# A change to a kernel

A Trainium2 kernel in Tile. Each change is traced through the code before it is run; then its result is given, and at the end why.

## The inputs

From the reference program:

~~~python
D_MODEL = 1024
BATCH = 1
SEQ = 512
DEPTH = 1
GRID_W = 64
CTX_LEN = 256
N_HEADS = 4
D_KEY = D_MODEL // 2
D_VAL = D_MODEL
HEAD_K = D_KEY // N_HEADS
HEAD_V = D_VAL // N_HEADS
DECAY_RANK = 16
DECAY_TAU = 16.0
CHUNK = 64
D_CONV = D_MODEL
CONV_W = 3
D_FF = ((-(-8 * D_MODEL // 3)) + 255) // 256 * 256
EPS = 1e-6
IN_SPLITS = (D_KEY, D_KEY, D_VAL, D_VAL, 2 * DECAY_RANK, D_CONV, D_CONV, D_CONV, D_MODEL, D_MODEL)
N_IN = sum(IN_SPLITS)
kernel_name = "hybrid_gla_shortconv_dit_block"
_drawn_inputs = setup_inputs
def setup_inputs(seed: int = 0) -> dict:
    key = jax.random.key(seed)
    ks = jax.random.split(key, 20)
    nrm = lambda k, shape, s: jax.random.normal(k, shape, jnp.float32) * s
    return {
        "x": nrm(ks[0], (BATCH, SEQ, D_MODEL), 1.0),
        "c": nrm(ks[1], (BATCH, D_MODEL), 1.0),
        "ctx": nrm(ks[2], (BATCH, CTX_LEN, D_MODEL), 1.0),
        "c_ctx": nrm(ks[3], (D_MODEL,), 1.0),
        "w_ada": nrm(ks[4], (DEPTH, D_MODEL, 6 * D_MODEL), 0.5 * D_MODEL ** -0.5),
        "b_ada": nrm(ks[5], (DEPTH, 6 * D_MODEL), 0.01),
        "g_mix": 1.0 + nrm(ks[6], (DEPTH, D_MODEL), 0.02),
        "w_in": nrm(ks[7], (DEPTH, D_MODEL, N_IN), D_MODEL ** -0.5),
        "w_dec_up": nrm(ks[8], (DEPTH, 2, DECAY_RANK, D_KEY), DECAY_RANK ** -0.5),
        "b_dec": nrm(ks[9], (DEPTH, 2, D_KEY), 0.1),
        "g_head": 1.0 + nrm(ks[10], (DEPTH, HEAD_V), 0.02),
        "w_gla_out": nrm(ks[11], (DEPTH, D_VAL, D_MODEL), D_VAL ** -0.5),
        "w_conv": nrm(ks[12], (DEPTH, CONV_W, D_CONV), CONV_W ** -0.5),
        "w_conv_out": nrm(ks[13], (DEPTH, D_CONV, D_MODEL), D_CONV ** -0.5),
        "w_mix_out": nrm(ks[14], (DEPTH, D_MODEL, D_MODEL), D_MODEL ** -0.5),
        "g_ffn": 1.0 + nrm(ks[15], (DEPTH, D_MODEL), 0.02),
        "w_ffn_in": nrm(ks[16], (DEPTH, D_MODEL, 2 * D_FF), D_MODEL ** -0.5),
        "w_ffn_out": nrm(ks[17], (DEPTH, D_FF, D_MODEL), D_FF ** -0.5),
        "g_final": 1.0 + nrm(ks[18], (D_MODEL,), 0.02),
    }
def setup_inputs(seed=0):
    import zlib
    import numpy as np
    out = dict(_drawn_inputs(seed))
    spreads = {}
    factors = {'ctx': 14.554,
     'c_ctx': 22.611,
     'b_ada': 4.45,
     'g_mix': 6.622,
     'w_dec_up': 3.214,
     'b_dec': 64.0,
     'g_head': 176.717,
     'g_ffn': 64.0,
     'g_final': 23.818}
    for name, (base, spread) in spreads.items():
        noise = np.random.default_rng([zlib.crc32(name.encode()), seed]).standard_normal(out[name].shape)
        drawn = base * np.exp(spread * noise) if base else spread * noise
        out[name] = __import__('jax').numpy.asarray(drawn.astype(out[name].dtype))
    for name, factor in factors.items():
        out[name] = (out[name] * factor).astype(out[name].dtype)
    return out
~~~

## The kernel

This version passes the check below.

~~~python
from contextlib import ExitStack
import concourse.bass as bass
import concourse.tile as tile
from concourse import mybir
from concourse._compat import with_exitstack
from concourse.masks import make_identity
F32 = mybir.dt.float32
F32R = mybir.dt.float32r
BF16 = mybir.dt.bfloat16
U8 = mybir.dt.uint8
AF = mybir.ActivationFunctionType
ALU = mybir.AluOpType
PSUM = bass.MemoryType.PSUM
P = 128
D = 1024
KT = D // P
T = 512
TC = 256
NT = T // P
NC_ = TC // P
H = 4
HV = 256
CH = 64
DFF = 2816
FT = DFF // P
EPS = 1e-6
INV_TAU = 1.0 / 16.0
QSCALE = 128.0 ** -0.5
CQ, CK, CV, CG, CD = 0, 512, 1024, 2048, 3072
CCB, CCC, CCH, CGA, CGB = 3104, 4128, 5152, 6176, 7200
R_C, R_CC, R_GM, R_GF, R_BA, R_GH, R_BD, R_WC, R_N = 0, 8, 16, 24, 32, 80, 82, 90, 114
@with_exitstack
def hybrid_block(ctx: ExitStack, tc: tile.TileContext, x, c, ctxt, c_ctx, w_ada, b_ada, g_mix, w_in,
                 w_dec_up, b_dec, g_head, w_gla_out, w_conv, w_conv_out, w_mix_out, g_ffn,
                 w_ffn_in, w_ffn_out, g_final, out):
    nc = tc.nc
    x, ctxt, out = x[0], ctxt[0], out[0]
    w_ada, w_in, w_gla_out, w_conv_out, w_mix_out = (w[0] for w in (w_ada, w_in, w_gla_out, w_conv_out, w_mix_out))
    w_ffn_in, w_ffn_out = w_ffn_in[0], w_ffn_out[0]
    cst = ctx.enter_context(tc.tile_pool(name="cst", bufs=1))
    wp = ctx.enter_context(tc.tile_pool(name="wp", bufs=3))
    up = ctx.enter_context(tc.tile_pool(name="up", bufs=1))
    sm = ctx.enter_context(tc.tile_pool(name="sm", bufs=4))
    ps = ctx.enter_context(tc.tile_pool(name="ps", bufs=8, space=PSUM))
    NU = 34
    NX = 49
    def u2(name, dt=F32, shape=(P, 512)):
        return up.tile(list(shape), dt, tag="u2", name=name, bufs=NU)
    def ux(name, dt=F32, shape=(P, 512)):
        return ep.tile(list(shape), dt, tag="ux", name=name, bufs=NX)
    def bank(name, shape=(P, 512)):
        return ps.tile(list(shape), F32, tag="ps", name=name, bufs=3)
    def gbank(name, shape=(P, 512)):
        return ps.tile(list(shape), F32, tag="pg", name=name, bufs=5)
    def f32(ap):
        return ap.bitcast(F32)
    def split(src, hi, lo):
        nc.scalar.copy(hi, src)
        nc.vector.tensor_sub(lo, src, f32(hi))
    def raw_unit(src, name):
        a, b = src.shape[0] // P, src.shape[1]
        r = wp.tile([P, a, b], F32, tag="raw", name=f"r_{name}", bufs=4)
        nc.sync.dma_start(r, src.rearrange("(a p) b -> p a b", p=P))
        return r
    def split_raw(r, name):
        shp = list(r.shape)
        hi = wp.tile(shp, F32R, tag="whi", name=f"h_{name}", bufs=3)
        lo = wp.tile(shp, F32R, tag="wlo", name=f"l_{name}", bufs=3)
        split(r, hi, lo)
        return hi, lo
    class Slab:
        def __init__(self, w, c0, n, name, k0=0, k1=KT):
            per = 1024 // n
            self.u = []
            for k in range(k0, k1, per):
                e = min(k + per, k1)
                hl = split_raw(raw_unit(w[k * P:e * P, c0:c0 + n], f"{name}_{k}"), f"{name}_{k}")
                self.u += [(hl, i) for i in range(e - k)]
            self.k0 = k0
        def at(self, k, cs):
            (hi, lo), i = self.u[k - self.k0]
            return hi[:, i, cs], lo[:, i, cs]
    def mm3(o, a, b, start, stop):
        nc.tensor.matmul(o, a[0], b[0], start=start, stop=False)
        nc.tensor.matmul(o, a[0], b[1], start=False, stop=False)
        nc.tensor.matmul(o, a[1], b[0], start=False, stop=stop)
    ident = cst.tile([P, P], F32, name="ident")
    make_identity(nc, ident)
    ones = cst.tile([P, P], F32, name="ones")
    nc.vector.memset(ones, 1.0)
    eps = cst.tile([P, 1], F32, name="eps")
    nc.vector.memset(eps, EPS)
    smask = cst.tile([P, TC + T], BF16, name="smask")
    nc.vector.memset(smask, 1.0)
    nc.vector.memset(smask.rearrange("p (n c) -> p n c", c=CH)[:, :, 0:1], 0.0)
    zeros = cst.tile([P, T], BF16, name="zeros")
    nc.vector.memset(zeros, 0.0)
    masks = []
    for d in range(2):
        m = u2(f"m{d}")
        s = 1 if d == 0 else -1
        nc.gpsimd.memset(m, 1.0)
        nc.gpsimd.affine_select(out=m[:, :P], in_=m[:, :P], compare_op=ALU.is_ge, fill=0.0, base=0,
                                pattern=[[s, P]], channel_multiplier=-s)
        mk = cst.tile([P, NT, P], U8, name=f"mask{d}")
        for s_ in range(NT):
            nc.vector.tensor_copy(mk[:, s_, :], m[:, :P])
        masks.append(mk)
    vrow = u2("vrow")
    for r0, src in ((R_C, c), (R_CC, c_ctx.unsqueeze(0)), (R_GM, g_mix), (R_GF, g_ffn), (R_BA, b_ada), (R_GH, g_head)):
        n = src.shape[1] // P
        nc.sync.dma_start(vrow[r0:r0 + n, :P], src.rearrange("o (r f) -> (o r) f", f=P))
    nc.sync.dma_start(vrow[R_BD:R_BD + 8, :P], b_dec[0].rearrange("d (r f) -> (d r) f", f=P))
    nc.sync.dma_start(vrow[R_WC:R_WC + 24, :P], w_conv[0].rearrange("d (r f) -> (d r) f", f=P))
    vps = bank("vps")
    nc.tensor.transpose(vps[:, :R_N], vrow[:R_N, :P], ident[:R_N, :R_N])
    vec = cst.tile([P, R_N], F32, name="vec")
    nc.vector.tensor_copy(vec, vps[:, :R_N])
    c2 = cst.tile([P, 16], F32, name="c2")
    nc.scalar.activation(c2, vec[:, R_C:R_C + 16], AF.Silu)
    c2v = c2.rearrange("p (s k) -> p k s", s=2)
    def rstd_of(ss, n, width, name):
        r = sm.tile([P, n], F32, tag=f"rs{n}", name=f"rs_{name}")
        nc.scalar.activation(r, ss, AF.Ln, bias=eps, scale=1.0 / width)
        nc.scalar.activation(r, r, AF.Exp, scale=-0.5)
        return r
    hp = tc.alloc_tile_pool(name="hp", bufs=1)
    xsT = hp.tile([P, KT, T], F32, name="xsT")
    xcT = hp.tile([P, KT, TC], F32, name="xcT")
    for i in range(NT + NC_):
        src, dst, j = (x, xsT, i) if i < NT else (ctxt, xcT, i - NT)
        xt = raw_unit(src[j * P:(j + 1) * P, :], f"x{i}")[:, 0, :]
        junk = wp.tile([P, D], F32, tag="whi", name=f"junk{i}", bufs=3)
        ss = sm.tile([P, 1], F32, tag="ss", name=f"ss{i}")
        nc.scalar.activation(junk, xt, AF.Square, accum_out=ss)
        r = rstd_of(ss, 1, D, f"x{i}")
        xs = wp.tile([P, D], F32, tag="wlo", name=f"xs{i}", bufs=3)
        nc.vector.tensor_scalar_mul(xs, xt, r)
        for hh_ in range(2):
            tp = gbank(f"xtp{i}_{hh_}", (P, 4, P))
            for k in range(4):
                nc.tensor.transpose(tp[:, k, :], xs[:, (hh_ * 4 + k) * P:(hh_ * 4 + k + 1) * P], ident)
            nc.any.tensor_copy(dst[:, hh_ * 4:hh_ * 4 + 4, j * P:(j + 1) * P], tp)
    modT = cst.tile([P, 16, 2], F32, name="modT")
    for s_ in range(8):
        row = gbank(f"ada{s_}")
        for q in range(2):
            r = raw_unit(w_ada[q * 512:(q + 1) * 512, s_ * 256:(s_ + 1) * 256], f"wa{s_}_{q}")
            for k in range(4):
                nc.tensor.matmul(row[0:2, :256], c2v[:, q * 4 + k, :], r[:, k, :],
                                 start=(q + k == 0), stop=(q == 1 and k == 3))
        rsb = sm.tile([2, 256], F32, tag="adar", name=f"adar{s_}", bufs=2)
        nc.vector.tensor_copy(rsb, row[0:2, :256])
        cp = gbank(f"adac{s_}")
        for k in range(2):
            nc.tensor.transpose(cp[:, 2 * k:2 * k + 2], rsb[:, k * P:(k + 1) * P], ident[0:2, 0:2])
        nc.vector.tensor_tensor(modT[:, 2 * s_:2 * s_ + 2, :], cp[:, 0:4].rearrange("p (f s) -> p f s", s=2),
                                vec[:, R_BA + 2 * s_:R_BA + 2 * s_ + 2].unsqueeze(2).broadcast_to([P, 2, 2]), ALU.add)
    gs = cst.tile([P, KT, 2], F32, name="gs")
    nc.vector.scalar_tensor_tensor(gs, modT[:, KT:2 * KT, :], 1.0,
                                   vec[:, R_GM:R_GM + KT].unsqueeze(2).broadcast_to([P, KT, 2]), ALU.add, ALU.mult)
    h, hc = [], []
    for k in range(KT):
        tmp = u2(f"ht{k}")
        nc.vector.tensor_scalar(tmp, xsT[:, k, :], gs[:, k, 0:1], modT[:, k, 0:1], ALU.mult, ALU.add)
        hi, lo = u2(f"hh{k}", F32R), u2(f"hl{k}", F32R)
        split(tmp, hi, lo)
        h.append((hi, lo))
        if k % 2 == 0:
            tmp = u2(f"hct{k}", F32, (P, 2, TC))
            hi, lo = u2(f"hch{k}", F32R, (P, 2, TC)), u2(f"hcl{k}", F32R, (P, 2, TC))
            for m in range(2):
                nc.vector.tensor_scalar(tmp[:, m, :], xcT[:, k + m, :], gs[:, k + m, 1:2], modT[:, k + m, 1:2],
                                        ALU.mult, ALU.add)
            split(tmp, hi, lo)
            hc += [(hi[:, m, :], lo[:, m, :]) for m in range(2)]
    hp.release()
    def proj(slab, j, name, rhs=None, lo=0, n=T, o=None):
        rhs = rhs or h
        o = bank(name) if o is None else o
        for k in range(KT):
            mm3(o[:, lo:lo + n], slab.at(k, slice(j * P, (j + 1) * P)),
                (rhs[k][0][:, lo:lo + n], rhs[k][1][:, lo:lo + n]), k == 0, k == KT - 1)
        return o
    wdu = cst.tile([P, 512], F32R, name="wdu")
    wraw = u2("wraw")
    whi_ = u2("wdhi", F32R)
    for d in range(2):
        for r in range(4):
            nc.sync.dma_start(wraw[d * 64 + r * 16:d * 64 + r * 16 + 16, :], w_dec_up[0, d])
    nc.vector.tensor_copy(whi_, wraw)
    for d in range(2):
        a = d * 64
        nc.vector.tensor_copy(wdu[a:a + 32, :], f32(whi_)[a:a + 32, :])
        nc.vector.tensor_sub(wdu[a + 32:a + 64, :], wraw[a + 32:a + 64, :], f32(whi_)[a + 32:a + 64, :])
    ddT = cst.tile([P, TC + T], F32R, name="ddT")
    gp = tc.alloc_tile_pool(name="gp", bufs=1)
    og = []
    def g3(name, bufs, dt=F32, tag="g3"):
        return gp.tile([P, TC + T], dt, tag=tag, name=name, bufs=bufs)
    TP = []
    for d in range(2):
        t = gp.tile([P, NT, P], F32, name=f"TP{d}")
        nc.vector.memset(t, 0.0)
        TP.append(t)
    for hd in range(H):
        n = HV + 32 if hd == 0 else HV
        units = []
        per = 1024 // n
        for k in range(0, KT, per):
            e = min(k + per, KT)
            r = wp.tile([P, e - k, n], F32, tag="raw", name=f"r_v{hd}_{k}", bufs=4)
            nc.sync.dma_start(r[:, :, :HV], w_in[k * P:e * P, CV + hd * HV:CV + (hd + 1) * HV].rearrange("(a p) b -> p a b", p=P))
            if hd == 0:
                nc.sync.dma_start(r[:, :, HV:], w_in[k * P:e * P, CD:CD + 32].rearrange("(a p) b -> p a b", p=P))
            hi, lo = split_raw(r, f"v{hd}_{k}")
            units += [(hi[:, i, :], lo[:, i, :]) for i in range(e - k)]
        v = []
        for i in range(NC_ + NT):
            o = bank(f"v{hd}_{i}")
            for k in range(KT):
                a = hc[k] if i < NC_ else h[k]
                j = (i if i < NC_ else i - NC_) * P
                a = (a[0][:, j:j + P], a[1][:, j:j + P])
                mm3(o[:, :n], a, units[k], k == 0, k == KT - 1)
            hi = gp.tile([P, HV], F32R, tag="vhi", name=f"vh{hd}_{i}", bufs=12)
            lo = gp.tile([P, HV], F32R, tag="vlo", name=f"vl{hd}_{i}", bufs=12)
            split(o[:, :HV], hi, lo)
            v.append((hi, lo))
            if hd == 0:
                st = gp.tile([P, 2, 2, 2, 16], F32, tag="st", name=f"st{i}", bufs=2)
                ddr = o[:, HV:HV + 32].rearrange("p (d r) -> p d r", d=2)
                ddh = gp.tile([P, 2, 16], F32R, tag="ddh", name=f"ddh{i}", bufs=2)
                nc.vector.tensor_copy(ddh, ddr)
                for m in range(2):
                    nc.vector.tensor_copy(st[:, :, m, 0, :], f32(ddh))
                    nc.vector.tensor_sub(st[:, :, m, 1, :], ddr, f32(ddh))
                tp = bank(f"ddt{i}")
                nc.tensor.transpose(tp[:, :P], st.rearrange("p a b c d -> p (a b c d)"), ident)
                nc.vector.tensor_copy(ddT[:, i * P:(i + 1) * P], tp[:, :P])
        r = []
        for q in range(2):
            t = wp.tile([P, 4, 256], F32, tag="raw", name=f"r_kq{hd}_{q}", bufs=4)
            nc.sync.dma_start(t[:, :, 0:P], w_in[q * 512:(q + 1) * 512, CK + hd * P:CK + (hd + 1) * P].rearrange("(a p) b -> p a b", p=P))
            nc.sync.dma_start(t[:, :, P:], w_in[q * 512:(q + 1) * 512, CQ + hd * P:CQ + (hd + 1) * P].rearrange("(a p) b -> p a b", p=P))
            r.append(split_raw(t, f"kq{hd}_{q}"))
        kq = Slab.__new__(Slab)
        kq.u, kq.k0 = [(r[k // 4], k % 4) for k in range(KT)], 0
        kT = g3(f"kT{hd}", 2, tag="kT")
        o = proj(kq, 0, f"kc{hd}", rhs=hc, n=TC)
        nc.scalar.copy(kT[:, :TC], o[:, :TC])
        o = proj(kq, 0, f"kl{hd}")
        nc.scalar.copy(kT[:, TC:], o)
        o = proj(kq, 1, f"q{hd}")
        qT = gp.tile([P, T], F32, tag="qT", name=f"qT{hd}", bufs=2)
        nc.vector.tensor_scalar_mul(qT, o, QSCALE)
        gsl = Slab(w_in, CG + hd * HV, HV, f"g{hd}")
        sg = []
        for j in range(2):
            o = proj(gsl, j, f"g{hd}_{j}")
            t = gp.tile([P, T], F32, tag="sg", name=f"sg{hd}_{j}", bufs=4)
            nc.scalar.activation(t, o, AF.Silu)
            sg.append(t)
        oacc = []
        for i in range(2):
            oacc.append(gbank(f"o{hd}{i}", (P, 2, HV)))
            nc.tensor.matmul(oacc[i].rearrange("p s c -> p (s c)"), zeros[:, :P], zeros, start=True, stop=False)
        for d in range(2):
            bd = vec[:, R_BD + d * H + hd:R_BD + d * H + hd + 1]
            t1, la, b = g3(f"t1_{hd}{d}", 4), g3(f"la_{hd}{d}", 4), g3(f"b_{hd}{d}", 4)
            for (o0, n_) in ((0, TC), (TC, T)):
                z = gbank(f"z{hd}{d}{o0}")
                nc.tensor.matmul(z[:, :n_], wdu[d * 64:(d + 1) * 64, hd * P:(hd + 1) * P], ddT[d * 64:(d + 1) * 64, o0:o0 + n_],
                                 start=True, stop=True)
                nc.scalar.activation(t1[:, o0:o0 + n_], z[:, :n_], AF.Abs, bias=bd)
                nc.vector.tensor_scalar(la[:, o0:o0 + n_], z[:, :n_], bd, 0.0, ALU.add, ALU.min)
            nc.scalar.activation(t1, t1, AF.Exp, scale=-1.0)
            nc.scalar.activation(t1, t1, AF.Ln, bias=1.0)
            nc.vector.tensor_sub(la, la, t1)
            if d == 0:
                nc.vector.tensor_tensor_scan(b, smask, la, 0.0, ALU.mult, ALU.add)
                mid, last = CH // 2 - 1, CH - 1
                first_half, second_half = 0, 1
            else:
                nc.vector.tensor_tensor_scan(b[:, ::-1], smask, la[:, ::-1], 0.0, ALU.mult, ALU.add)
                mid, last = CH // 2, 0
                first_half, second_half = 1, 0
            bc = b.rearrange("p (n c) -> p n c", c=CH)
            NCH = (TC + T) // CH
            NLC = T // CH
            lat = bc[:, TC // CH:, :]
            X1 = gp.tile([P, NLC, CH], F32, tag="g2", name=f"X1_{hd}{d}", bufs=6)
            nc.vector.tensor_tensor(X1, lat, lat[:, :, mid:mid + 1].broadcast_to([P, NLC, CH]), ALU.subtract)
            k2 = g3(f"k2_{hd}{d}", 4)
            k2c = k2.rearrange("p (n c) -> p n c", c=CH)
            nc.vector.tensor_tensor(k2c, bc, bc[:, :, last:last + 1].broadcast_to([P, NCH, CH]), ALU.subtract)
            q1 = gp.tile([P, T], F32, tag="g2", name=f"q1_{hd}{d}", bufs=6)
            k1 = gp.tile([P, T], F32, tag="g2", name=f"k1_{hd}{d}", bufs=6)
            q2 = gp.tile([P, T], F32, tag="g2", name=f"q2_{hd}{d}", bufs=6)
            X1f = X1.rearrange("p n c -> p (n c)")
            nc.scalar.activation(q1, X1f, AF.Exp, scale=INV_TAU)
            nc.scalar.activation(k1, X1f, AF.Exp, scale=-INV_TAU)
            nc.scalar.activation(q2, b[:, TC:], AF.Exp, scale=INV_TAU)
            nc.scalar.activation(k2, k2, AF.Exp, scale=-INV_TAU)
            ed = sm.tile([P, NCH], F32, tag="ed", name=f"ed{hd}{d}")
            nc.scalar.activation(ed, bc[:, :, last], AF.Exp, scale=INV_TAU)
            nc.vector.tensor_mul(q1, q1, qT)
            nc.vector.tensor_mul(k1, k1, kT[:, TC:])
            nc.vector.tensor_mul(q2, q2, qT)
            nc.vector.tensor_mul(k2, k2, kT)
            F = gbank(f"F{hd}{d}", (P, NT, P))
            nc.tensor.matmul(F.rearrange("p s c -> p (s c)"), zeros[:, :P], zeros, start=True, stop=True)
            HC = CH // 2
            for s_ in range(NT):
                for c_ in range(2):
                    for hf in range(2):
                        ko = c_ * CH + hf * HC
                        q0, q1_ = (c_ * CH, (c_ + 1) * CH) if hf == first_half else (ko, ko + HC)
                        nc.tensor.matmul(F[ko:ko + HC, s_, q0:q1_], k1[:, s_ * P + ko:s_ * P + ko + HC],
                                         q1[:, s_ * P + q0:s_ * P + q1_], start=True, stop=True)
                ko, qo = first_half * CH, second_half * CH
                nc.tensor.matmul(F[ko:ko + CH, s_, qo:qo + CH], k2[:, TC + s_ * P + ko:TC + s_ * P + ko + CH],
                                 q2[:, s_ * P + qo:s_ * P + qo + CH], start=True, stop=True)
            nc.vector.copy_predicated(TP[d], masks[d], F)
            ed2 = ed.rearrange("p (s a) -> p s a", a=2)
            NS = NCH // 2
            q2p = q2.rearrange("p (s a c) -> p s a c", a=2, c=CH)
            k2p = k2.rearrange("p (s a c) -> p s a c", a=2, c=CH)
            nc.vector.tensor_tensor(q2p[:, :, second_half, :], q2p[:, :, second_half, :],
                                    ed2[:, NC_:, first_half:first_half + 1].broadcast_to([P, NT, CH]), ALU.mult)
            nc.vector.tensor_tensor(k2p[:, :, first_half, :], k2p[:, :, first_half, :],
                                    ed2[:, :, second_half:second_half + 1].broadcast_to([P, NS, CH]), ALU.mult)
            dec = sm.tile([P, NS], F32, tag="dec", name=f"dec{hd}{d}")
            nc.vector.tensor_tensor(dec, ed2[:, :, 0], ed2[:, :, 1], ALU.mult)
            qh = gp.tile([P, T], F32R, tag="qh", name=f"qh{hd}{d}", bufs=2)
            ql = gp.tile([P, T], F32R, tag="ql", name=f"ql{hd}{d}", bufs=2)
            split(q2, qh, ql)
            order = list(range(NS)) if d == 0 else [1, 0] + list(range(NS - 1, NC_ - 1, -1))
            S = None
            for idx, s_ in enumerate(order):
                if s_ >= NC_:
                    sh = gp.tile([P, HV], F32R, tag="Sh", name=f"Sh{hd}{d}{s_}", bufs=3)
                    sl_ = gp.tile([P, HV], F32R, tag="Sl", name=f"Sl{hd}{d}{s_}", bufs=3)
                    split(S, sh, sl_)
                    i = s_ - NC_
                    mm3(oacc[i // 2][:, i % 2, :], (qh[:, i * P:(i + 1) * P], ql[:, i * P:(i + 1) * P]), (sh, sl_), False, False)
                if idx == NS - 1:
                    break
                tp = gbank(f"kt{hd}{d}{s_}")
                nc.tensor.transpose(tp[:, :P], k2[:, s_ * P:(s_ + 1) * P], ident)
                kh = gp.tile([P, P], F32R, tag="kh", name=f"kh{hd}{d}{s_}", bufs=3)
                kl = gp.tile([P, P], F32R, tag="kl", name=f"kl{hd}{d}{s_}", bufs=3)
                split(tp[:, :P], kh, kl)
                kv = gbank(f"kv{hd}{d}{s_}")
                mm3(kv[:, :HV], (kh, kl), v[s_], True, True)
                Sn = gp.tile([P, HV], F32, tag="S", name=f"S{hd}{d}{s_}", bufs=4)
                if S is None:
                    nc.vector.tensor_copy(Sn, kv[:, :HV])
                else:
                    nc.vector.scalar_tensor_tensor(Sn, S, dec[:, s_:s_ + 1], kv[:, :HV], ALU.mult, ALU.add)
                S = Sn
        pf = gp.tile([P, T], F32, tag="g2", name=f"pf{hd}", bufs=6)
        ph = gp.tile([P, T], F32R, tag="ph", name=f"ph{hd}")
        pl = gp.tile([P, T], F32R, tag="pl", name=f"pl{hd}")
        nc.vector.tensor_add(pf, TP[0].rearrange("p s c -> p (s c)"), TP[1].rearrange("p s c -> p (s c)"))
        split(pf, ph, pl)
        ss = sm.tile([P, NT], F32, tag="sso", name=f"sso{hd}")
        ops = []
        for s_ in range(NT):
            o = oacc[s_ // 2][:, s_ % 2, :]
            sl = slice(s_ * P, (s_ + 1) * P)
            mm3(o, (ph[:, sl], pl[:, sl]), v[NC_ + s_], False, s_ % 2 == 1)
            ops.append(o)
        for s_ in range(NT):
            junk = gp.tile([P, HV], F32, tag="junk", name=f"ju{hd}{s_}")
            nc.scalar.activation(junk, ops[s_], AF.Square, accum_out=ss[:, s_:s_ + 1])
        r = rstd_of(ss, NT, HV, f"o{hd}")
        ot = [gbank(f"ot{hd}{j}") for j in range(2)]
        for s_ in range(NT):
            on = gp.tile([P, HV], F32, tag="on", name=f"on{hd}{s_}", bufs=2)
            nc.vector.tensor_scalar_mul(on, ops[s_], r[:, s_:s_ + 1])
            for j in range(2):
                nc.tensor.transpose(ot[j][:, s_ * P:(s_ + 1) * P], on[:, j * P:(j + 1) * P], ident)
        for j in range(2):
            t = u2(f"og{hd}{j}")
            nc.vector.scalar_tensor_tensor(t, ot[j], vec[:, R_GH + j:R_GH + j + 1], sg[j], ALU.mult, ALU.mult)
            og.append(t)
    mg = []
    for pr in range(KT // 2):
        sl_ = Slab(w_in, CGB + pr * 256, 256, f"gb{pr}")
        for j in range(2):
            o = proj(sl_, j, f"gb{pr}{j}")
            t = u2(f"m{pr}{j}")
            nc.scalar.activation(t, o, AF.Sigmoid)
            mg.append(t)
    gp.release()
    ep = ctx.enter_context(tc.tile_pool(name="ep", bufs=1))
    gt1 = [ux(f"gt1{i}") for i in range(2)]
    gt2 = [ux(f"gt2{i}") for i in range(2)]
    mod2 = cst.tile([P, 16], F32, name="mod2")
    for i in range(2):
        nc.sync.dma_start(gt1[i], b_ada[0, 2 * D + i * 512:2 * D + (i + 1) * 512].partition_broadcast(P))
        nc.sync.dma_start(gt2[i], b_ada[0, 5 * D + i * 512:5 * D + (i + 1) * 512].partition_broadcast(P))
    def ada_acc(s_):
        acc = ux(f"acc{s_}", F32, (P, 256))
        for q in range(2):
            r = raw_unit(w_ada[q * 512:(q + 1) * 512, s_ * 256:(s_ + 1) * 256], f"wa{s_}_{q}")
            for k in range(4):
                ck = c2[:, q * 4 + k:q * 4 + k + 1]
                if q + k == 0:
                    nc.vector.tensor_scalar_mul(acc, r[:, k, :], ck)
                else:
                    nc.vector.scalar_tensor_tensor(acc, r[:, k, :], ck, acc, ALU.mult, ALU.add)
        return acc
    def ada_gate(gt, m, q):
        acc = ada_acc(m * 4 + q)
        o = gbank(f"gt{m}{q}")
        nc.tensor.matmul(o[:, :256], ones, acc, start=True, stop=True)
        g_ = gt[q // 2][:, (q % 2) * 256:(q % 2 + 1) * 256]
        nc.vector.tensor_add(g_, g_, o[:, :256])
    def ada_mod(q):
        acc = ada_acc(12 + q)
        o = gbank(f"md{q}")
        for j in range(2):
            nc.tensor.matmul(o[:, 2 * j:2 * j + 2], acc[:, j * P:(j + 1) * P], ones[:, 0:2], start=True, stop=True)
        nc.vector.tensor_tensor(mod2[:, 2 * q:2 * q + 2], o[:, 0:4].rearrange("p (f s) -> p f s", s=2)[:, :, 0],
                                vec[:, R_BA + 24 + 2 * q:R_BA + 24 + 2 * q + 2], ALU.add)
    ada_steps = [lambda q=q: ada_gate(gt1, 2, q) for q in range(4)] + [lambda q=q: ada_mod(q) for q in range(8)]
    ada_steps += [lambda q=q: ada_gate(gt2, 5, q) for q in range(4)]
    ROWS, GW = T // CH, 64
    cu = []
    for pr in range(KT // 2):
        ada_steps.pop(0)()
        sl_ = Slab(w_in, CCC + pr * 256, 256, f"cc{pr}")
        ccs = []
        for j in range(2):
            o = proj(sl_, j, f"cc{pr}{j}")
            t = ux(f"cc{pr}{j}")
            nc.scalar.copy(t, o)
            ccs.append(t)
        ada_steps.pop(0)()
        sl_ = Slab(w_in, CCH + pr * 256, 256, f"ch{pr}")
        ucs = []
        for j in range(2):
            ct = 2 * pr + j
            o = proj(sl_, j, f"ch{pr}{j}")
            t = ux(f"u{ct}", F32, (P, ROWS, GW))
            nc.vector.tensor_mul(t, o.rearrange("p (r w) -> p r w", w=GW), ccs[j].rearrange("p (r w) -> p r w", w=GW))
            uc = ux(f"uc{ct}", F32, (P, ROWS, GW))
            w_ = [vec[:, R_WC + i * KT + ct:R_WC + i * KT + ct + 1] for i in range(3)]
            nc.vector.tensor_scalar_mul(uc, t, w_[1])
            nc.vector.scalar_tensor_tensor(uc[:, :, 1:], t[:, :, :GW - 1], w_[0], uc[:, :, 1:], ALU.mult, ALU.add)
            nc.vector.scalar_tensor_tensor(uc[:, :, :GW - 1], t[:, :, 1:], w_[2], uc[:, :, :GW - 1], ALU.mult, ALU.add)
            ucs.append(uc)
        ada_steps.pop(0)()
        sl_ = Slab(w_in, CCB + pr * 256, 256, f"cb{pr}")
        for j in range(2):
            o = proj(sl_, j, f"cb{pr}{j}")
            t = ux(f"cbu{pr}{j}")
            nc.vector.tensor_mul(t, o, ucs[j].rearrange("p r w -> p (r w)"))
            hi, lo = ux(f"cuh{pr}{j}", F32R), ux(f"cul{pr}{j}", F32R)
            split(t, hi, lo)
            cu.append((hi, lo))
    for pr in range(KT // 2):
        sl_ = Slab(w_conv_out, pr * 256, 256, f"co{pr}")
        for j in range(2):
            o = proj(sl_, j, f"yc{pr}{j}", rhs=cu)
            nc.vector.tensor_mul(mg[2 * pr + j], o, mg[2 * pr + j])
    oghl = []
    for i, t in enumerate(og):
        hi, lo = ux(f"ogh{i}", F32R), ux(f"ogl{i}", F32R)
        split(t, hi, lo)
        oghl.append((hi, lo))
    me = []
    for pr in range(KT // 2):
        sl_ = Slab(w_in, CGA + pr * 256, 256, f"ga{pr}")
        sa = []
        for j in range(2):
            o = proj(sl_, j, f"ga{pr}{j}")
            t = ux(f"sa{pr}{j}")
            nc.scalar.activation(t, o, AF.Sigmoid)
            sa.append(t)
        sl_ = Slab(w_gla_out, pr * 256, 256, f"go{pr}")
        for j in range(2):
            i = 2 * pr + j
            o = proj(sl_, j, f"yg{pr}{j}", rhs=oghl)
            t = ux(f"yg{pr}{j}")
            nc.vector.tensor_mul(t, o, sa[j])
            nc.vector.tensor_add(t, t, mg[i])
            hi, lo = ux(f"meh{i}", F32R), ux(f"mel{i}", F32R)
            split(t, hi, lo)
            me.append((hi, lo))
    for st_ in ada_steps:
        st_()
    gs2 = cst.tile([P, KT], F32, name="gs2")
    nc.vector.scalar_tensor_tensor(gs2, mod2[:, KT:], 1.0, vec[:, R_GF:R_GF + KT], ALU.add, ALU.mult)
    x1 = []
    for t in range(NT):
        xt = [u2(f"x1_{t}{i}") for i in range(2)]
        for i in range(2):
            nc.sync.dma_start(xt[i], x[t * P:(t + 1) * P, i * 512:(i + 1) * 512])
        x1.append(xt)
    sso = cst.tile([P, NT, 2], F32, name="ssm")
    h2 = [(u2(f"h2h{k}", F32R), u2(f"h2l{k}", F32R)) for k in range(KT)]
    for ch in range(2):
        sl_ = Slab(w_mix_out, ch * 512, 512, f"mx{ch}")
        for t in range(NT):
            o = gbank(f"mx{ch}{t}")
            for k in range(KT):
                mm3(o, tuple(a[:, t * P:(t + 1) * P] for a in me[k]), sl_.at(k, slice(0, 512)), k == 0, k == KT - 1)
            tmp = u2(f"mt{ch}{t}")
            nc.vector.tensor_mul(tmp, o, gt1[ch])
            nc.vector.tensor_add(x1[t][ch], x1[t][ch], tmp)
            nc.scalar.activation(tmp, x1[t][ch], AF.Square, accum_out=sso[:, t, ch:ch + 1])
    for t in range(NT):
        ss = sm.tile([P, 1], F32, tag="ss", name=f"s2_{t}")
        nc.vector.tensor_add(ss, sso[:, t, 0:1], sso[:, t, 1:2])
        r = rstd_of(ss, 1, D, f"f{t}")
        for q in range(2):
            xs = u2(f"xs2_{t}{q}")
            nc.vector.tensor_scalar_mul(xs, x1[t][q], r)
            tp = gbank(f"x1t{t}{q}", (P, 4, P))
            for k in range(4):
                kk = 4 * q + k
                nc.tensor.transpose(tp[:, k, :], xs[:, k * P:(k + 1) * P], ident)
            tmp = u2(f"h2t{t}{q}", F32, (P, 4, P))
            for k in range(4):
                kk = 4 * q + k
                nc.vector.tensor_scalar(tmp[:, k, :], tp[:, k, :], gs2[:, kk:kk + 1], mod2[:, kk:kk + 1], ALU.mult, ALU.add)
                split(tmp[:, k, :], h2[kk][0][:, t * P:(t + 1) * P], h2[kk][1][:, t * P:(t + 1) * P])
    act = []
    for pr in range(FT // 2):
        sa_ = Slab(w_ffn_in, pr * 256, 256, f"fa{pr}")
        sil = []
        for j in range(2):
            o = bank(f"fa{pr}{j}")
            if pr == 0:
                proj(sa_, j, "", rhs=h2, lo=0, n=256, o=o)
                proj(sa_, j, "", rhs=h2, lo=256, n=256, o=o)
            else:
                proj(sa_, j, "", rhs=h2, o=o)
            t = u2(f"sil{pr}{j}")
            nc.scalar.activation(t, o, AF.Silu)
            sil.append(t)
        sb_ = Slab(w_ffn_in, DFF + pr * 256, 256, f"fb{pr}")
        for j in range(2):
            o = proj(sb_, j, f"fb{pr}{j}", rhs=h2)
            nc.vector.tensor_mul(sil[j], sil[j], o)
            hi, lo = ux(f"ah{pr}{j}", F32R), ux(f"al{pr}{j}", F32R)
            split(sil[j], hi, lo)
            act.append((hi, lo))
    gfb = [u2(f"gfb{i}") for i in range(2)]
    for i in range(2):
        nc.sync.dma_start(gfb[i], g_final[i * 512:(i + 1) * 512].partition_broadcast(P))
    sso = cst.tile([P, NT, 2], F32, name="ssf")
    for ch in range(2):
        sl_ = Slab(w_ffn_out, ch * 512, 512, f"fo{ch}", 0, FT)
        obs = [(gbank if (t + ch) % 2 else bank)(f"fo{ch}{t}") for t in range(NT)]
        for k in range(FT):
            for t in range(NT):
                mm3(obs[t], tuple(a[:, t * P:(t + 1) * P] for a in act[k]), sl_.at(k, slice(0, 512)), k == 0, k == FT - 1)
        for t in range(NT):
            tmp = u2(f"ft{ch}{t}")
            nc.vector.tensor_mul(tmp, obs[t], gt2[ch])
            nc.vector.tensor_add(x1[t][ch], x1[t][ch], tmp)
            nc.scalar.activation(tmp, x1[t][ch], AF.Square, accum_out=sso[:, t, ch:ch + 1])
    for t in range(NT):
        ss = sm.tile([P, 1], F32, tag="ss", name=f"sf{t}")
        nc.vector.tensor_add(ss, sso[:, t, 0:1], sso[:, t, 1:2])
        r = rstd_of(ss, 1, D, f"fin{t}")
        for i in range(2):
            nc.vector.scalar_tensor_tensor(x1[t][i], x1[t][i], r, gfb[i], ALU.mult, ALU.mult)
            nc.sync.dma_start(out[t * P:(t + 1) * P, i * 512:(i + 1) * 512], x1[t][i])
_INS = ["x", "c", "ctx", "c_ctx", "w_ada", "b_ada", "g_mix", "w_in", "w_dec_up", "b_dec", "g_head", "w_gla_out",
        "w_conv", "w_conv_out", "w_mix_out", "g_ffn", "w_ffn_in", "w_ffn_out", "g_final"]
_OUTS = [((1, 512, 1024), "float32")]
def kernel(**inputs):
    import numpy as _np
    import concourse.bacc as _bacc
    import concourse.tile as _tile
    from concourse import mybir as _mybir
    from concourse.bass_utils import run_bass_kernel_spmd as _run
    nc = _bacc.Bacc("TRN2", target_bir_lowering=False, num_devices=1, dynamic_dma_scratch_size=1024)
    arrays, args = {}, []
    for name in _INS:
        a = _np.ascontiguousarray(inputs[name])
        arrays[f"in_{name}_dram"] = a
        args.append(nc.dram_tensor(f"in_{name}_dram", a.shape, _mybir.dt.from_np(a.dtype), kind="ExternalInput").ap())
    for i, (shape, dtype) in enumerate(_OUTS):
        dt = _mybir.dt.from_np(_np.dtype(dtype))
        args.append(nc.dram_tensor(f"out_{i}_dram", shape, dt, kind="ExternalOutput").ap())
    with _tile.TileContext(nc) as tc:
        hybrid_block(tc, *args)
    r = _run(nc, [arrays], core_ids=[0])
    return r.results[0]["out_0_dram"]
~~~

## The check

Each version is built for the chip and then run in the instruction-level simulator with its race detector on. The run must end, and the outputs must be finite and agree with the reference within bounds. A version can fail by a data race, a semaphore race, a deadlock, NaN or inf, wrong values, a read of memory that it has not written, or a refusal by the build. The simulator fills memory that was never written with NaN and refuses most reads of bytes that still belong to an earlier tile. Tile gives a tile its slot at its first write; tiles of one tag take their slots in the order in which the code first writes them, while other ready work may be reordered; a deadlock over slots is found when the kernel is built.

## Change 1, to the kernel above

~~~diff
--- before.py
+++ after.py
@@ -43,7 +43,7 @@
     sm = ctx.enter_context(tc.tile_pool(name="sm", bufs=4))
     ps = ctx.enter_context(tc.tile_pool(name="ps", bufs=8, space=PSUM))
     NU = 34
-    NX = 49
+    NX = 45
     def u2(name, dt=F32, shape=(P, 512)):
         return up.tile(list(shape), dt, tag="u2", name=name, bufs=NU)
     def ux(name, dt=F32, shape=(P, 512)):
@@ -64,8 +64,8 @@
         return r
     def split_raw(r, name):
         shp = list(r.shape)
-        hi = wp.tile(shp, F32R, tag="whi", name=f"h_{name}", bufs=3)
-        lo = wp.tile(shp, F32R, tag="wlo", name=f"l_{name}", bufs=3)
+        hi = wp.tile(shp, F32R, tag="whi", name=f"h_{name}", bufs=4)
+        lo = wp.tile(shp, F32R, tag="wlo", name=f"l_{name}", bufs=4)
         split(r, hi, lo)
         return hi, lo
     class Slab:
@@ -130,11 +130,11 @@
     for i in range(NT + NC_):
         src, dst, j = (x, xsT, i) if i < NT else (ctxt, xcT, i - NT)
         xt = raw_unit(src[j * P:(j + 1) * P, :], f"x{i}")[:, 0, :]
-        junk = wp.tile([P, D], F32, tag="whi", name=f"junk{i}", bufs=3)
+        junk = wp.tile([P, D], F32, tag="whi", name=f"junk{i}", bufs=4)
         ss = sm.tile([P, 1], F32, tag="ss", name=f"ss{i}")
         nc.scalar.activation(junk, xt, AF.Square, accum_out=ss)
         r = rstd_of(ss, 1, D, f"x{i}")
-        xs = wp.tile([P, D], F32, tag="wlo", name=f"xs{i}", bufs=3)
+        xs = wp.tile([P, D], F32, tag="wlo", name=f"xs{i}", bufs=4)
         nc.vector.tensor_scalar_mul(xs, xt, r)
         for hh_ in range(2):
             tp = gbank(f"xtp{i}_{hh_}", (P, 4, P))
@@ -195,6 +195,7 @@
         nc.vector.tensor_sub(wdu[a + 32:a + 64, :], wraw[a + 32:a + 64, :], f32(whi_)[a + 32:a + 64, :])
     ddT = cst.tile([P, TC + T], F32R, name="ddT")
     gp = tc.alloc_tile_pool(name="gp", bufs=1)
+    tc.keep_in_program_order(nc.scalar.preload_act_table_set("natural_log_exp_and_others"))
     og = []
     def g3(name, bufs, dt=F32, tag="g3"):
         return gp.tile([P, TC + T], dt, tag=tag, name=name, bufs=bufs)
@@ -254,13 +255,6 @@
         o = proj(kq, 1, f"q{hd}")
         qT = gp.tile([P, T], F32, tag="qT", name=f"qT{hd}", bufs=2)
         nc.vector.tensor_scalar_mul(qT, o, QSCALE)
-        gsl = Slab(w_in, CG + hd * HV, HV, f"g{hd}")
-        sg = []
-        for j in range(2):
-            o = proj(gsl, j, f"g{hd}_{j}")
-            t = gp.tile([P, T], F32, tag="sg", name=f"sg{hd}_{j}", bufs=4)
-            nc.scalar.activation(t, o, AF.Silu)
-            sg.append(t)
         oacc = []
         for i in range(2):
             oacc.append(gbank(f"o{hd}{i}", (P, 2, HV)))
@@ -383,8 +377,15 @@
                 nc.tensor.transpose(ot[j][:, s_ * P:(s_ + 1) * P], on[:, j * P:(j + 1) * P], ident)
         for j in range(2):
             t = u2(f"og{hd}{j}")
-            nc.vector.scalar_tensor_tensor(t, ot[j], vec[:, R_GH + j:R_GH + j + 1], sg[j], ALU.mult, ALU.mult)
+            nc.vector.tensor_scalar_mul(t, ot[j], vec[:, R_GH + j:R_GH + j + 1])
             og.append(t)
+    for hd in range(H):
+        sl_ = Slab(w_in, CG + hd * HV, HV, f"g{hd}")
+        for j in range(2):
+            o = proj(sl_, j, f"g{hd}_{j}")
+            t = u2(f"sg{hd}_{j}")
+            nc.scalar.activation(t, o, AF.Silu)
+            nc.vector.tensor_mul(og[2 * hd + j], og[2 * hd + j], t)
     mg = []
     for pr in range(KT // 2):
         sl_ = Slab(w_in, CGB + pr * 256, 256, f"gb{pr}")
~~~

### Trace

1. The diff, hunk by hunk.
- Hunk 1: `NX` 49 to 45; slots of tag `ux` in pool `ep`, 2 KiB per partition each.
- Hunk 2: tags `whi`, `wlo` in pool `wp` go from 3 to 4 slots, 4 KiB each.
- Hunk 3: `junk` and `xs` follow with `bufs=4` on the same two tags.
- Hunk 4: a ScalarE table preload after `gp` is allocated, wrapped in `tc.keep_in_program_order`.
- Hunk 5: slab `gsl`, its two `proj` banks (tag `ps`) and tag `sg` leave the head loop.
- Hunk 6: `og` is written by `tensor_scalar_mul` from `ot[j]`. A new loop after the heads makes eight `sg` tiles on tag `u2` and multiplies `og` in place.

2. SBUF space. `whi` and `wlo` gain 2 x 4096 = 8192 bytes per partition. In the `ep` phase `ux` loses 4 x 2048 = 8192 bytes, so the net is zero. In the `gp` phase `sg` (4 x 2048 = 8192 bytes) is gone, again net zero. In the `hp` phase: `u2` 68 KiB, `raw` 4 x 4 = 16, `whi` and `wlo` 32, `hp` 16 + 8 = 24, which is 140 KiB plus constants. The `ep` phase carries 90 KiB in place of 24, so `hp` is far from the peak. Space does not grow at either peak.

3. Are the tags consistent? Every `whi` and `wlo` call reads `bufs=4` after hunks 2 and 3. More slots only loosen the waits.

4. Rule used for slot counts: a tile takes a free slot at its first write, tiles of one tag are first written in code order, and a slot frees when all accessors finish. A deadlock needs a full tag whose holders all depend on the blocked write. The rule is checked against the passing code: in the FFN phase `ux` holds `gt2` (2) plus 44 `act` tiles, which is 46 of 49. `u2` there holds `x1` 8, `h2` 16 and transients. A strict ring of slots would already block on `gt2`, so allocation is from a free pool and the live count decides.

5. `ux` up to the convolution, with 45 slots. Long-lived: `gt1` 2, `gt2` 2. `cu` grows by 4 per `pr` to 16. Transients per trip: three `acc`, two `cc`, two `u`, two `uc`, two `cbu`, 11 at most. The peak is 4 + 16 + 11 = 31, inside 45.

6. `ux` through the merge. `oghl` adds 16 while `cu` is still held, giving 36; `cu` frees after the `co` projections, which depend on no later `ux` tile. Then `me` grows to 16: 4 + 16 + 16 = 36, plus `sa` 2 and `yg` 1, giving 39. If `cu` is still held, the writes wait for the `co` matmuls and go on. The last four `acc` tiles are transient. This phase fits.

7. `ux` in the FFN. `FT = DFF // P` = 22, and the loop runs `FT // 2` = 11 trips with `j` in 0..1. Each does `hi, lo = ux(f"ah{pr}{j}", F32R), ux(f"al{pr}{j}", F32R)`. That is 11 x 2 x 2 = 44 tiles. Their readers are
`mm3(obs[t], tuple(a[:, t * P:(t + 1) * P] for a in act[k]), sl_.at(k, slice(0, 512)), k == 0, k == FT - 1)`
inside `for ch in range(2)`, so each `act[k]` is read for `ch` = 0 and again for `ch` = 1. `gt1` and `me` are free by then, after the `mx` loop. `gt2[0]` and `gt2[1]` were written at the start of `ep` and are last read by `nc.vector.tensor_mul(tmp, obs[t], gt2[ch])`.

8. Running that loop. Held after `pr` = 0: 2 + 4 = 6. After `pr` = 5: 2 + 24 = 26. After `pr` = 9: 2 + 40 = 42. At `pr` = 10, `j` = 0: `ah100` makes 43 and `al100` 44. At `j` = 1: `ah101` takes slot 45 of 45. `al101`, the low half of `act[21]`, written by `nc.vector.tensor_sub(lo, src, f32(hi))`, needs a 46th.

9. Can any holder free a slot first?
- `gt2[0]` is read only after `obs[t]` of `ch` = 0 completes, which needs `k` = 21. There `nc.tensor.matmul(o, a[1], b[0], start=False, stop=stop)` reads `al101`. It cannot free.
- `gt2[1]` needs `ch` = 1, `k` = 21 in the same way.
- `act[0]` frees once its `ch` = 1, `k` = 0 matmuls run, for all four `t`. Ready work may be reordered, so the question is whether these can run ahead of the end of `ch` = 0.

10. Two resources decide that. The weights come first: `Slab(w_ffn_out, ch * 512, 512, ..., 0, FT)` has `per` = 2 and 11 units per `ch` on `whi` and `wlo`. With 4 slots, unit 10 of `ch` = 0 (`k` = 20, 21) stays held and three slots are free, so units of `ch` = 1 can be written. The banks come second: `obs = [(gbank if (t + ch) % 2 else bank)(...)]`. For `ch` = 0, `t` = 0 and 2 use tag `ps`, and `t` = 1 and 3 use `pg`. For `ch` = 1, `t` = 0 and 2 use `pg`, and `t` = 1 and 3 use `ps`. `pg` needs 4 of 5 slots and fits. `ps` has `bufs=3`: `fo00` and `fo02` hold two until their `tensor_mul`, `fo11` can take the third, and `fo13` finds none.

11. The chain closes. `al101` waits for a `ux` slot. Every `act[k]` has a reader into `fo13`. `fo13` waits for `fo00` or `fo02` to free, since `fo11` also needs `k` = 21. Those free only after the `k` = 21 matmul that reads `al101`. No schedule breaks this cycle: 46 tiles must be live and 45 slots exist.

12. The new `sg` loop on `u2`, 34 slots. `h` holds 16 and `og` 8; `hc` (8) frees after the last head's `kc` projection. `sg` is transient, so 25 to 26 are held, then `mg` adds 8 for 32. Even with `hc` still held, 32 + 1 fits. No blockage here.

13. Values and operands. `og` = `ot` x `g_head`, then x Silu, the same product as before. `og[2 * hd + j]` matches the append order, and it is written in the head loop before the in-place multiply. `tensor_scalar_mul` has one PSUM input and an SBUF pointer scalar on VectorE. `tensor_mul` has two SBUF inputs starting at partition 0. The removed block carried only the `sg` dependency, which moved with it.

14. The preload. The Trainium skill, "ScalarE: Activation LUTs", names this set as holding exp and ln, and says the compiler puts a load before any activation that needs one, so Silu and Sigmoid stay correct. Its neighbours are the `split` copies. On the two calls themselves the Trainium skill does not say, and their definitions are not printed; the verdict does not rest on them.

15. Weighing. The one fault the printed lines show is the `ux` shortage of steps 8 to 11, certain on every schedule and found at build time as a slot deadlock. Space, operands and values close cleanly. The forecast is a deadlock at the write of `al101`.

Verdict before the run: it deadlocks (chance of passing: 4 in 100).

### Result

The version deadlocked.

~~~text
DeadlockException: Deadlock detected!
Tile al101_7713 (needed by I-7715, InstTensorTensor from kernel.py::59) is waiting for a slot of tag 'ux' of pool 'ep' (bufs=45); all of that tag's slots are held by ah00_6302, ah01_6332, ah100_7682, ah101_7712, ah10_6440, ah11_6470, ah20_6578, ah21_6608, ah30_6716, ah31_6746, ah40_6854, ah41_6884, ah50_6992, ah51_7022, ah60_7130, ah61_7160, ah70_7268, ah71_7298, ah80_7406, ah81_7436, ah90_7544, ah91_7574, al00_6303, al01_6333, al100_7683, al10_6441, al11_6471, al20_6579, al21_6609, al30_6717, al31_6747, al40_6855, al41_6885, al50_6993, al51_7023, al60_7131, al61_7161, al70_7269, al71_7299, al [cut]
Tile h_fo1_6_8091 (needed by I-8093, InstTensorCopy from kernel.py::58) is waiting for a slot of tag 'whi' of pool 'wp' (bufs=4); all of that tag's slots are held by h_fo0_20_7783, h_fo1_0_8073, h_fo1_2_8079, h_fo1_4_8085.
Tile r_fo1_14_8113 (needed by I-8114, InstDMACopy from kernel.py::63) is waiting for a slot of tag 'raw' of pool 'wp' (bufs=4); all of that tag's slots are held by r_fo1_10_8101, r_fo1_12_8107, r_fo1_6_8089, r_fo1_8_8095.
Tile fo13_8140 (needed by I-8150, InstMatmult from kernel.py::84) is waiting for a slot of tag 'ps' of pool 'ps' (bufs=3); all of that tag's slots are held by fo00_7787, fo02_7789, fo11_8138.
If the tiles on a line above must be live at the same time, raise bufs= for their tag or give some of them another tag.
  line 593, in kernel: with _tile.TileContext(nc) as tc:
~~~

## Trying a fix

Steps 7 to 11 found this fault: `al101_7713` is the 46th live `ux` tile against `bufs=45`, and `fo13_8140` finds `ps` held by `fo00`, `fo02` and `fo11`. The holder list is cut. `NX = 45` is the faulty line; the repair must supply one slot.

~~~diff
--- before.py
+++ after.py
@@ -44,5 +44,5 @@
     ps = ctx.enter_context(tc.tile_pool(name="ps", bufs=8, space=PSUM))
     NU = 34
-    NX = 45
+    NX = 46
     def u2(name, dt=F32, shape=(P, 512)):
         return up.tile(list(shape), dt, tag="u2", name=name, bufs=NU)
~~~

With 46 slots the two `gt2` tiles and 44 `act` tiles are all live together, so `al101` is written and the `k` = 21 matmuls can finish. The risk is space: the `ep` phase grows by 2 KiB, to 68 + 48 + 92 = 208 KiB before constants and small tiles. The `gp` phase already needs about 207.25 KiB beside them, so the peak rises by only 0.75 KiB. A value fault hidden behind the deadlock is possible but unlikely. Chance of passing: 89 in 100.

The patched version passed the check.

The pass confirms that 46 `ux` slots let the build and the simulated run finish, with room for the added 2 KiB. It was not run on a chip. The patch cures the fault for the check, adds no ordering, and gives up one of the four slots that the change took from `ux`. Giving the last `act` pair the tag `u2`, which has spare slots in the FFN loop, is another place to mend; it was not tried.

## Why change 1 failed

Tiles of one tag that must be live together need that many `bufs=`, as the closing line of the message says; reordering helps only if some holder can finish without the tile that waits. In the passing kernel `NX = 49` left three slots above the peak of 46, so the readers of `ch` = 0 never had to release anything before `al101` was written.

On a chip. The build stops while the instructions are being ordered, so no program exists and nothing reaches a chip.

The trace in hindsight. Steps 8 to 11 decided it and hold, but for one clause of step 9: the count against the slots, and the escape through `ch` = 1 closed by the banks. The message bears out steps 8 and 10, and on `whi` it shows that three units of `ch` = 1 were written, as step 10 expected. That clause is false as worded: `gt2[0]` is not read only after `obs[t]` of `ch` = 0 completes, since `nc.vector.tensor_add(g_, g_, o[:, :256])` in `ada_gate` reads it earlier. Its last read is the one that holds the slot, as step 7 says, so the conclusion stands. Step 14 left the two preload calls open; the patched version keeps them and passes, so the build accepts them. It also keeps the moved `sg` loop, with values within bounds. Step 4 inferred allocation from a free pool, which agrees with the message and with the pass at 46.

To carry over. When the `bufs` of a shared tag is lowered, count that tag's tiles at the phase of peak liveness, including early tiles whose last reader comes after the newest tile is consumed. Then test whether reordered work could free a slot, by counting the slots of the other tags that work needs.
